# A change to a kernel

A Trainium2 kernel in raw Bass. Each change is traced through the code before it is run; then its result is given, and at the end why.

## The inputs

From the reference program:

~~~python
D_MODEL = 1024
BATCH = 1
SEQ = 256
DEPTH = 1
MLA_HEADS = 8
MLA_Q_RANK = 384
MLA_KV_RANK = 256
MLA_NOPE_DIM = 128
MLA_ROPE_DIM = 64
MLA_V_DIM = D_MODEL // MLA_HEADS
ROPE_THETA = 10000.0
Q_BLOCK = 128
DIL_GROUPS = ((128, 1), (512, 4), (2048, 16))
DIL_HEADS = 8
DIL_HEAD_DIM = D_MODEL // DIL_HEADS
N_DIL_HEADS = len(DIL_GROUPS) * DIL_HEADS
REL_BUCKETS = 32
REL_MAX_DIST = 1024
N_EXPERTS = 16
EC_CAPACITY_FACTOR = 2
D_FF_EXPERT = 2 * D_MODEL
N_BRANCHES = 2
NORM_EPS = 1e-6
NEG_INF = -1e30
COLS_DIL = len(DIL_GROUPS) * 3 * DIL_HEADS * DIL_HEAD_DIM
SPLIT_SIZES = (MLA_Q_RANK, MLA_KV_RANK, MLA_ROPE_DIM, COLS_DIL, N_BRANCHES * D_MODEL)
D_IN = sum(SPLIT_SIZES)
DEPTH_2 = 2
N_MIXERS = 2
N_SSD_LAYERS = (DEPTH_2 + N_MIXERS - 1) // N_MIXERS
N_LRU_LAYERS = DEPTH_2 // N_MIXERS
SSD_EXPAND = 2
SSD_D_INNER = SSD_EXPAND * D_MODEL
SSD_HEADDIM = 64
SSD_HEADS = SSD_D_INNER // SSD_HEADDIM
SSD_GROUPS = 4
SSD_HPG = SSD_HEADS // SSD_GROUPS
SSD_D_STATE = 128
def setup_inputs(seed=0):
    out = dict(first_inputs(seed))
    for name, value in second_inputs(seed + 1).items():
        if name != "x":
            out[name + "_2"] = value
    return out
def setup_inputs(seed=0):
    import zlib
    import numpy as np
    out = dict(_drawn_inputs(seed))
    spreads = {}
    factors = {'g_norm_mix': 6.433,
     'g_q_lat': 8.0,
     'g_kv_lat': 8.0,
     'g_norm_ffn': 3.61,
     'ssd_conv_b_2': 3.615,
     'lru_b_in_2': 2.698,
     'lru_conv_b_2': 2.911,
     'lru_b_gx_2': 26.328,
     'lru_b_ga_2': 46.653,
     'lru_b_out_2': 3.82,
     'ffn_conv_b_2': 4.27}
    for name, (base, spread) in spreads.items():
        noise = np.random.default_rng([zlib.crc32(name.encode()), seed]).standard_normal(out[name].shape)
        drawn = base * np.exp(spread * noise) if base else spread * noise
        out[name] = __import__('jax').numpy.asarray(drawn.astype(out[name].dtype))
    for name, factor in factors.items():
        out[name] = (out[name] * factor).astype(out[name].dtype)
    return out
~~~

## The kernel

This version passes the check below. Parts that the changes do not touch are left out, as marked.

~~~python
from contextlib import ExitStack
import numpy as np
import concourse.bass as bass
from concourse import mybir
ACT = mybir.ActivationFunctionType
ALU = mybir.AluOpType
AX = mybir.AxisListType
F32 = mybir.dt.float32
F32R = mybir.dt.float32r
BF16 = mybir.dt.bfloat16
I32 = mybir.dt.int32
SLAB = 2048
# ... lines 13 to 16 left out
LEAD = 3
SLABS_MIX = 81
SLABS_EXPERTS = 384
# ... lines 20 to 28 left out
SMALL = [
    ("c", 8), ("b_ada", 48), ("g_norm_mix", 8), ("g_q_lat", 3), ("g_kv_lat", 2),
# ... lines 31 to 66 left out
    def wait(self, sem, n=None):
        n = sem.n if n is None else n
        if n:
            self.items.append((sem, n))
# ... lines 71 to 81 left out
    def link(self):
        if self.last[1] is None:
            self.count(self.own)
        self.wait(self.last[1], self.last[3])
# ... lines 86 to 97 left out
def af(q, out, in_, func, sem=None, bias=0.0, scale=1.0, accum=None):
    if accum is None:
        q.do(lambda e: e.activation(out, in_, func, bias=bias, scale=scale), sem)
    else:
        q.do(lambda e: e.activation(out, in_, func, bias=bias, scale=scale, accum_out=accum), sem)
def tt(q, out, a, b, op, sem=None):
    q.do(lambda e: e.tensor_tensor(out, a, b, op), sem)
def ts(q, out, a, s, op, sem=None):
    q.do(lambda e: e.tensor_scalar(out, a, s, None, op), sem)
def ts2(q, out, a, s, op, s2, op2, sem=None):
    q.do(lambda e: e.tensor_scalar(out, a, s, s2, op, op2), sem)
def stt(q, out, a, s, b, op, op2, sem=None):
    q.do(lambda e: e.scalar_tensor_tensor(out, a, s, b, op, op2), sem)
# ... lines 111 to 124 left out
def slab_before(n):
    first = SLABS_MIX + SLABS_EXPERTS
    if n < SLABS_MIX:
        return n - SLOTS_MIX
    if n < first + 4:
# ... lines 130 to 148 left out
def plan(steps):
    out, chunks, need, loads = [], [], [], []
    chunk, floor = None, 0
    for st in steps:
        if st[0] == "w":
            _, recipe, width, fn = st
# ... lines 155 to 159 left out
            out.append(("w", chunk, chunk.used, width, fn))
# ... lines 161 to 190 left out
def cut(k, c, wait):
    at = (c.id % NSB) * CHUNK
    raw = k.w(k.slot_at[slot_of(c.slab)] + c.off, c.used)
    hi, lo = k.SH[:, at:at + c.used], k.SL[:, at:at + c.used]
# ... lines 195 to 197 left out
    af(k.act, hi, raw, ACT.Copy, k.hi_cut)
    value = k.hi_cut.n
    def rest():
        k.dve.wait(k.hi_cut, value)
        tt(k.dve, lo, raw, hi.bitcast(F32), ALU.subtract, k.lo_cut)
# ... lines 203 to 205 left out
    later(k, wait, rest) if wait else rest()
def cut_upto(k, at, end):
    while k.n_cut < min(len(k.chunks), end) and k.chunks[k.n_cut].floor <= at:
        cut(k, k.chunks[k.n_cut], LO_LATER if k.n_cut > at + 1 else 0)
        k.n_cut += 1
def later(k, steps, fn):
    k.due.append((k.clock + steps, fn))
# ... lines 213 to 219 left out
def run(k, steps):
    current = None
    for st in steps:
        if st[0] == "w":
            _, c, off, width, fn = st
            if current is not c:
                current = c
                cut_upto(k, c.id, c.id + 1 + AHEAD)
# ... lines 228 to 231 left out
            fn(k.SH[:, at:at + width], k.SL[:, at:at + width])
            if off + width == c.used:
                k.chunk_end[c.id] = k.pe.count(k.products)
        elif st[0] == "s":
            _, slab, fn = st
            s = slot_of(slab.slab)
            k.pe.wait(k.landed[s], k.slab_landed[slab.slab])
            fn(k.w(k.slot_at[s], SLAB))
            k.slab_used[slab.slab] = (k.products, k.pe.count(k.products))
            feed(k)
        elif st[0] == "open":
            k.act.wait(k.products)
            cut_upto(k, st[1], st[1] + AHEAD)
        else:
            st[1]()
def weave(steps, items, skip):
    places = [i for i, st in enumerate(steps) if st[0] == "w"][skip:]
    at = {}
    for j, item in enumerate(items):
        at.setdefault(places[(j * len(places)) // len(items)], []).append(item)
    out = []
    for i, st in enumerate(steps):
        out.append(st)
        out += at.get(i, [])
    return out
def mm3(k, out, hi, lo, xh, xl, first, last):
    mm(k.pe, out, hi, xh, first, False)
    mm(k.pe, out, hi, xl, False, False)
    mm(k.pe, out, lo, xh, False, last)
# ... lines 261 to 265 left out
def pair(k, halves, done, need=lambda act: None, width=128):
    state = {}
    def tile(h, i, n, act):
        def fn(hi, lo):
            if h == 0:
                if i == 0:
                    state["b"] = dense_bank(k)
                need(act)
            out = k.ps[state["b"]][0:width, h * 256:h * 256 + 256]
            mm3(k, out, hi, lo, k.AH[:, act, :], k.AL[:, act, :], i == 0, i == n - 1)
        return fn
    steps = []
    for h, parts in enumerate(halves):
        for i, (recipe, act) in enumerate(parts):
            steps.append(("w", recipe, width, tile(h, i, len(parts), act)))
    steps.append(("x", lambda: done(state["b"], k.pe.count(k.products))))
    return steps
def fan(k, pairs, dones, need, before):
    state = {}
    n = len(pairs[0][0])
    def tile(p, h, i):
        recipe, act = pairs[p][h][i]
        def fn(hi, lo):
            if i == 0 and h == 0:
                state[p] = dense_bank(k)
            if p == 0 and h == 0:
                need(act)
            out = k.ps[state[p]][:, h * 256:h * 256 + 256]
            mm3(k, out, hi, lo, k.AH[:, act, :], k.AL[:, act, :], i == 0 and h == 0, i == n - 1)
        return fn
    steps = []
    for i in range(n):
        steps.append(("x", before[i]))
        for p in range(len(pairs)):
            for h in range(len(pairs[p])):
                steps.append(("w", pairs[p][h][i][0], 128, tile(p, h, i)))
            if i == n - 1:
                steps.append(("x", lambda p=p: dones[p](state[p], k.pe.count(k.products))))
    return steps
def out_tiles(k, name, lead, acts, major, need, done):
    n = len(acts)
    def tile(o, i):
        def fn(hi, lo):
            b, s = o // 2, o % 2
            if i == 0 and s == 0:
                k.pe.wait(k.read[b])
            if o == 0:
                need(i)
            mm3(k, k.ps[b][:, 256 * s:256 * s + 256], hi, lo, k.AH[:, acts[i], :], k.AL[:, acts[i], :],
                i == 0 and s == 0, i == n - 1)
        return ("w", (name, lead, 128 * i, [(128 * o, 128)]), 128, fn)
    first = [[tile(o, i) for o in range(8)] for i in range(major)]
    rest = []
    for p in range(4):
        rest += [tile(o, i) for o in (2 * p, 2 * p + 1) for i in range(major, n)]
        rest.append(("x", lambda p=p: done(p, k.pe.count(k.products))))
    return first, rest
def token_pair(k, recipes, acts, done, need=lambda act: None):
    state = {}
    def tile(i):
        def fn(hi, lo):
            if i == 0:
                state["b"] = dense_bank(k)
            need(acts[i])
            for t in range(2):
                q = slice(t * 128, t * 128 + 128)
                xh, xl = k.AH[:, acts[i], q], k.AL[:, acts[i], q]
                out = k.ps[state["b"]][:, t * 256:t * 256 + 256]
                mm(k.pe, out, xh, hi, i == 0 and t == 0, False)
                mm(k.pe, out, xl, hi, False, False)
                mm(k.pe, out, xh, lo, False, i == len(recipes) - 1)
        return fn
    steps = [("w", recipe, 256, tile(i)) for i, recipe in enumerate(recipes)]
    steps.append(("x", lambda: done(state["b"], k.pe.count(k.products))))
    return steps
def split(k, t, dst, sem, scale=1.0, wait=0, then=None):
    hi, lo = k.AH[:, dst, :], k.AL[:, dst, :]
    af(k.act, hi, t, ACT.Copy, k.hi_split, scale=scale)
    value = k.hi_split.n
    def rest():
        k.dve.wait(k.hi_split, value)
        stt(k.dve, lo, t, scale, hi.bitcast(F32), ALU.mult, ALU.subtract, sem)
        if then is not None:
            then()
    later(k, wait, rest) if wait else rest()
def squares_of(k, p, src, last=3):
# ... lines 352 to 357 left out
    if p and p != last:
        k.dve.wait(k.squared)
        tt(k.dve, k.w(k.sqsum, 512), k.w(k.sqsum, 512), sq, ALU.add, k.sq_added)
# ... lines 361 to 375 left out
def root_sqrt(k, b, v, n, R):
    k.act.wait(k.products, v)
    af(k.act, R, k.ps[b][:, 0:256], ACT.Sqrt, k.read[b], bias=col(k, "eps"), scale=1.0 / n)
# ... lines 379 to 381 left out
def col(k, name, i=0, n=1):
    at = k.small + SMALL_AT[name] + i
    return k.w(at, n)
def mod(k, v, i=0, n=1):
    return k.w(k.mod + 8 * v + i, n)
# ... lines 387 to 390 left out
def setup(nc, ctx, small, stream):
# ... lines 392 to 396 left out
    k.stored, k.hi_cut, k.lo_cut, k.hi_split = [sem(n) for n in ("stored", "hi_cut", "lo_cut", "hi_split")]
    k.h_split, k.squared, k.sq_added, k.rooted = [sem(n) for n in ("h_split", "squared", "sq_added", "rooted")]
    k.ones_set, k.cond_set, k.mod_set, k.pos_set = [sem(n) for n in ("ones_set", "cond_set", "mod_set", "pos_set")]
# ... lines 400 to 404 left out
    k.gated, k.mix_split, k.x_set, k.shifted = [sem(n) for n in ("gated", "mix_split", "x_set", "shifted")]
# ... lines 406 to 415 left out
    k.read = [sem(f"bank_read{i}") for i in range(8)]
    k.landed = [sem(f"landed{i}") for i in range(SLOTS_EXPERTS)]
    k.SH, k.SL = sb("SH", [128, NSB * CHUNK], F32R), sb("SL", [128, NSB * CHUNK], F32R)
    k.AH, k.AL = sb("AH", [128, 16, 256], F32R), sb("AL", [128, 16, 256], F32R)
    k.size = (212800 - 4 * (2 * NSB * CHUNK + 2 * 4096)) // 4
    AR = sb("AR", [128, k.size], F32)
    k.ps = [ctx.enter_context(nc.psum_tensor(f"PS{i}", [128, 512], F32)) for i in range(8)]
# ... lines 423 to 429 left out
    k.small, k.ident_at, k.mod = alloc(N_SMALL), alloc(128), alloc(48)
# ... lines 431 to 446 left out
def bias_setup(k, positions, rel, const, x):
# ... lines 448 to 468 left out
    ts(dve, k.PK, k.PK, col(k, "threshold"), ALU.subtract, k.pos_set)
    d, r = k.w(k.scr, 96), k.w(k.scr + 96, 96)
    dve.wait(k.rel_in)
    tt(dve, d, u[:, 0:96], u[:, 96:192], ALU.subtract)
    dve.link()
    for p in range(3):
        cp(dve, k.table[p], d if p == 0 else r, k.table_set)
        dve.link()
        if p < 2:
            tt(dve, r, d if p == 0 else r, k.table[p], ALU.subtract)
# ... lines 479 to 482 left out
def bias_units(k):
    k.n_bias, k.bias_end, k.bias_wait = 0, [], []
    units = [(0, qt, c) for qt in range(2) for c in range(4)] + [(g, qt, 0) for g in (1, 2) for qt in range(2)]
    def unit(u):
        def fn():
            if u is not None:
                k.bias_wait.append(bias_steps(k, *u))
            if len(k.bias_wait) > 2 or u is None:
                bias_sum(k, *k.bias_wait.pop(0))
        return ("x", fn)
    return [unit(u) for u in units + [None] * 2]
def bias_steps(k, g, qt, c):
# ... lines 495 to 507 left out
        at = 32 * qt if g == 1 else 64 + 32 * qt
# ... lines 509 to 513 left out
    tt(k.dve, out, a, b, ALU.is_ge, k.steps_set)
    return buf, i, k.steps_set.n, g, qt, c, n
def bias_sum(k, buf, i, ready, g, qt, c, n):
    b = 4 + i % 2
    bank = k.ps[b]
    steps = buf.rearrange("p (k q) -> p k q", q=128)
# ... lines 520 to 528 left out
    at = k.z.BM + [0, 4096, 5120][g]
# ... lines 530 to 533 left out
    if g == 0:
# ... lines 535 to 537 left out
        tt(k.dve, dst, src, msk.unsqueeze(1).to_broadcast([128, 8, 4, 16]), ALU.add, k.read[b])
# ... lines 539 to 542 left out
def rotary(k):
    z, dve, act = k.z, k.dve, k.act
    ang, n = k.w(z.OB, 256), k.w(z.OB + 256, 256)
    k.COS, k.SIN = k.w(z.CS, 256), k.w(z.CS + 256, 256)
    magic = 12582912.0
    two_pi = 2.0 * np.pi
    c1 = 6.28125
    c2 = float(np.float32(np.round((two_pi - c1) * 2 ** 20) / 2 ** 20))
    c3 = float(np.float32(two_pi - c1 - c2))
    pi = 3.1415925
    dve.wait(k.pos_set)
    ts(dve, ang, k.PF, col(k, "inv_freq"), ALU.mult)
    dve.link()
    ts2(dve, n, ang, float(1.0 / two_pi), ALU.mult, magic, ALU.add)
    dve.link()
    ts(dve, n, n, magic, ALU.subtract)
    dve.link()
    for c in (c1, c2, c3):
        stt(dve, ang, n, -c, ang, ALU.mult, ALU.add)
        dve.link()
    ts2(dve, k.SIN, ang, pi, ALU.min, -pi, ALU.max, k.wave_set)
    ts(dve, ang, ang, float(np.pi / 2), ALU.add)
    dve.link()
    ts2(dve, n, ang, pi, ALU.is_gt, float(two_pi), ALU.mult)
    dve.link()
    tt(dve, ang, ang, n, ALU.subtract)
    dve.link()
    ts2(dve, k.COS, ang, pi, ALU.min, -pi, ALU.max, k.wave_set)
    act.wait(k.wave_set)
    af(act, k.SIN, k.SIN, ACT.Sin, k.sin_set)
    af(act, k.COS, k.COS, ACT.Sin, k.sin_set)
    act.wait(k.classes_in)
    af(act, k.classes, k.classes_raw, ACT.Copy, k.classes_set)
def rotary_sign(k):
    k.dve.wait(k.sin_set)
    ts(k.dve, k.SIN, k.SIN, col(k, "sign"), ALU.mult)
    k.dve.link()
def rotate(k, out):
    def done(b, v):
        t = k.w(k.scr + 512, 512)
        k.dve.wait(k.products, v)
        tt(k.dve, t[:, 0:256], k.ps[b][:, 0:256], k.COS, ALU.mult)
        tt(k.dve, t[:, 256:512], k.ps[b][:, 256:512], k.SIN, ALU.mult, k.read[b])
        k.dve.link()
        tt(k.dve, out, t[:, 0:256], t[:, 256:512], ALU.add, k.rope_set)
    return done
def attend(k, u):
    i = len(k.units)
    k.units.append(u)
# ... lines 592 to 594 left out
    S, T, O = k.ps[sb], k.ps[tb], k.ps[ob]
# ... lines 596 to 600 left out
    def scores():
# ... lines 602 to 612 left out
        else:
# ... lines 614 to 616 left out
            kr = k.w(z.KR, 256)[r, :]
# ... lines 618 to 622 left out
    def maxima():
        dve.wait(k.products, u.scored)
        if i >= 2:
            dve.wait(k.products, k.units[i - 2].turned)
        if dil:
            scale = 128.0 ** -0.5
# ... lines 629 to 633 left out
            stt(dve, P[:, 0:256], S[:, 0:256], scale, b0, ALU.mult, ALU.add)
            stt(dve, P[:, 256:384].rearrange("p (c k) -> p c k", c=2),
                S[:, 256:384].rearrange("p (c k) -> p c k", c=2), scale, b1, ALU.mult, ALU.add)
            stt(dve, P[:, 384:512].rearrange("p (c k) -> p c k", c=8),
                S[:, 384:512].rearrange("p (c k) -> p c k", c=8), scale, b2, ALU.mult, ALU.add, k.read[sb])
            dve.link()
            red(dve, nm[:, 0:1], P, ALU.max, k.maxed, negate=True)
        else:
            scale = 192.0 ** -0.5
            red(dve, nm, S[:, :].rearrange("p (t k) -> p t k", t=2), ALU.max, negate=True)
            dve.link()
            ts(dve, nm, nm, scale, ALU.mult, k.maxed)
        u.maxed = k.maxed.n
    def exps():
        act.wait(k.maxed, u.maxed)
        if dil:
            af(act, P, P, ACT.Exp, k.exps, bias=nm[:, 0:1], accum=den[:, 0:1])
        else:
            if i >= 2:
                act.wait(k.products, k.units[i - 2].turned)
            for a in range(2):
                c = slice(256 * a, 256 * a + 256)
                af(act, P[:, c], S[:, c], ACT.Exp, k.read[sb] if a else None, bias=nm[:, a:a + 1],
                   scale=192.0 ** -0.5, accum=den[:, a:a + 1])
    def divide():
# ... lines 659 to 663 left out
        else:
# ... lines 665 to 668 left out
            tt(dve, P3, P3, den.unsqueeze(2).to_broadcast([128, 2, 256]), ALU.mult, k.probs)
        u.probs = k.probs.n
    def turn():
# ... lines 672 to 678 left out
        if i >= 2:
            act.wait(k.products, k.units[i - 2].valued)
# ... lines 681 to 707 left out
def ada_third(k, third, cond):
    steps = []
    def slab(i):
        def fn(ap):
            if i == 0:
                k.pe.wait(k.cond_set)
                k.pe.wait(k.read[3])
            for j in range(4):
                mm(k.pe, k.ps[3][32 * j:32 * j + 32, :], cond[:, i:i + 1].to_broadcast([128, 32]),
                   ap[:, 512 * j:512 * j + 512], i == 0, i == 7)
        return fn
    for i in range(8):
        steps.append(("s", [(0, ("w_ada", (0,), 128 * i, [(2048 * third, SLAB)]))], slab(i)))
    def done():
        raw = k.w(k.sqsum, 512)
        k.dve.wait(k.products)
        cp(k.dve, raw, k.ps[3][:, :], k.read[3])
        k.pe.wait(k.read[3])
        k.pe.wait(k.const_in)
        k.pe.wait(k.read[7])
        for c in range(4):
            tr(k.pe, k.ps[7][:, 128 * c:128 * c + 128], raw[:, 128 * c:128 * c + 128], k.ident)
        k.pe.count(k.products)
        dst = k.w(k.mod + 16 * third, 16).rearrange("p (j c) -> p c j", c=4)
        src = k.ps[7][:, :].rearrange("p (c j r) -> p c j r", c=4, r=32)[:, :, :, 0]
        b = col(k, "b_ada", 16 * third, 16).rearrange("p (j c) -> p c j", c=4)
        k.dve.wait(k.products)
        tt(k.dve, dst, src, b, ALU.add, k.read[7])
        k.mod_read7 = k.read[7].n
    steps.append(("x", done))
    return steps
def first_mix(k, positions, rel, const, x):
    z = k.z = State()
    z.BM, z.DB, z.P, z.QN, z.KN = k.alloc(5376), [k.alloc(4608), k.alloc(4608)], k.alloc(2048), k.alloc(2048), k.alloc(2048)
    z.QR, z.VM, z.KR, z.CS, z.OB = k.alloc(1024), k.alloc(2048), k.alloc(256), k.alloc(512), k.alloc(2048)
    k.dense = [0, 1, 2]
    pe, act, dve = k.pe, k.act, k.dve
    k.attended, k.units = {}, []
    cond = k.w(k.misc + 352, 8)
    act.wait(k.small_in)
    af(act, cond, col(k, "c", 0, 8), ACT.Silu, k.cond_set)
    bias_setup(k, positions, rel, const, x)
    units = bias_units(k)
    XR = [k.w(z.DB[1] + 256 * i, 256) for i in range(8)]
    def x_sums():
        k.act.wait(k.x_in)
        for p in range(4):
            squares_of(k, p, k.w(k.X + 512 * p, 512))
        sum_squares(k, 6)
    def x_root():
        root(k, 6, k.sq_summed, 1024, k.R)
        dve.wait(k.rooted)
        dve.wait(k.x_in)
        for i in range(8):
# ... lines 762 to 796 stand in the diff
    def latent(at, n):
        def done(b, v):
            act.wait(k.products, v)
# ... lines 800 to 807 stand in the diff
        at, n, dst, g, b = lat[j]
        sq = k.w(k.sq, 768)
        for m in range(3):
            act.wait(k.read[m], k.latent_read[m])
        if j:
            act.wait(k.products, sums[0])
        af(act, sq[:, 0:256 * n], k.w(at, 256 * n), ACT.Square, k.squared)
        pe.wait(k.squared)
        pe.wait(k.read[b])
        for i in range(n):
            mm(pe, k.ps[b][:, 0:256], k.ones, sq[:, 256 * i:256 * i + 256], i == 0, i == n - 1)
        sums[j] = pe.count(k.products)
    def latent_tile(j, i):
        at, n, dst, g, b = lat[j]
        t = k.w(at + 256 * i, 256)
        dve.wait(k.rooted)
        for m in range(3):
            dve.wait(k.read[m], k.latent_read[m])
        stt(dve, t, t, col(k, g, i), RL[j], ALU.mult, ALU.mult, k.scaled)
        act.wait(k.scaled)
        split(k, t, dst + i, k.latent_split)
    lat_work = [("x", lambda: latent_sums(0)), ("x", lambda: latent_sums(1))]
    lat_work += [("x", lambda j=j: root(k, lat[j][4], sums[j], 128 * lat[j][1], RL[j])) for j in range(2)]
    lat_work += [("x", lambda j=j, i=i: latent_tile(j, i)) for j in range(2) for i in range(lat[j][1])]
    dil_read = {}
    def dil_steps(c):
        db = z.DB[c % 2]
        def evac(at):
            def done(b, v):
                act.wait(k.products, v)
                if c >= 2 and at == db:
                    act.wait(k.products, k.dil_valued[2 * c - 3])
                af(act, k.w(at, 512), k.ps[b][:, :], ACT.Copy, k.read[b])
                dil_read[c] = [k.read[j].n for j in range(3)]
            return done
        out = []
        for g in range(3):
            for part in range(2):
                c0 = 704 + (g * 3 + part) * 1024 + 256 * c
                out.append(pair(k, [tile([(c0, 128)]), tile([(c0 + 128, 128)])], evac(db + 1536 * g + 512 * part)))
            c0 = 704 + (g * 3 + 2) * 1024 + 256 * c
            out.append(token_pair(k, [win(i, [(c0, 256)]) for i in range(8)], list(range(8)), evac(db + 1536 * g + 1024)))
# ... lines 850 to 865 left out
    for h in range(0, 8, 2):
        up.append(pair(k, [[(uq(i, [(192 * (h + s), 128)]), 8 + i) for i in range(3)] for s in range(2)],
                       up_done(flat(z.QN + 256 * h)), lat_ready))
    for h in range(0, 8, 2):
        c0, c1 = 192 * h + 128, 192 * (h + 1) + 128
        cols = [[(c0, 64), (c1, 64)], [(c0 + 32, 32), (c0, 32), (c1 + 32, 32), (c1, 32)]]
        up.append(pair(k, [[(uq(i, cols[s]), 8 + i) for i in range(3)] for s in range(2)],
                       rotate(k, k.w(z.QR + 128 * h, 256)), lat_ready))
    for h in range(0, 8, 2):
        up.append(pair(k, [[(ukv(i, [(256 * (h + s), 128)]), 11 + i) for i in range(2)] for s in range(2)],
                       up_done(flat(z.KN + 256 * h)), lat_ready))
    for h in range(0, 8, 2):
        def vm(b, h=h):
            dst = k.w(z.VM, 2048).rearrange("p (t c) -> p t c", t=2)[:, :, 128 * h:128 * h + 256]
            return dst, k.ps[b][:, :].rearrange("p (t c) -> p t c", t=2)
        up.append(token_pair(k, [ukv(i, [(256 * h + 128, 128), (256 * h + 384, 128)]) for i in range(2)],
                             [11, 12], up_done(vm), lat_ready))
    def gate_done(d):
        def done(b, v):
            t = k.w(k.scr + 512 * (d % 2), 512)
            oa, ob = k.w(z.QN + 256 * d, 256), k.w(z.OB + 256 * d, 256)
            act.wait(k.products, v)
            act.wait(k.gated)
            af(act, t, k.ps[b][:, :], ACT.Tanh, k.read[b], scale=0.5)
            tanh = k.read[b].n
            def mix():
                dve.wait(k.read[b], tanh)
                dve.wait(k.read[7], k.attended["mla", d])
                dve.wait(k.read[7], k.attended["dil", d])
                stt(dve, oa, t[:, 0:256], 1.0, oa, ALU.add, ALU.mult)
                stt(dve, ob, t[:, 256:512], 1.0, ob, ALU.add, ALU.mult)
                dve.link()
                tt(dve, oa, oa, ob, ALU.add, k.gated)
                act.wait(k.gated)
                split(k, oa, 8 + d, k.mix_split, 0.5)
            later(k, 2, mix)
        return done
    gates = [pair(k, [tile([(9920 + 128 * d, 128)]), tile([(10944 + 128 * d, 128)])], gate_done(d)) for d in range(8)]
    k.dil_valued = {}
    def dil_ready(c):
        def need():
            for j in range(3):
                pe.wait(k.read[j], dil_read[c][j])
        return need
    def mla_ready():
        for j in range(3):
            pe.wait(k.read[j], up_read[0][j])
        pe.wait(k.rope_set)
    dil = [[Unit("dil", h, t, dil_ready(c)) for h in (2 * c, 2 * c + 1) for t in range(2)]
           for c in range(4)]
# ... lines 916 to 923 stand in the diff
        body += ([begin(dil[0][i // 2])] if i < 8 else []) + up[i] + up[i + 1]
    plan2 = [dil[1][0], mla[0], dil[1][1], mla[1], dil[1][2], mla[2], dil[1][3], mla[3], None]
    plan3 = [dil[2][0], mla[4], dil[2][1], mla[5], dil[2][2], mla[6], dil[2][3], mla[7], None]
    plan4 = [dil[3][0], dil[3][1], dil[3][2], dil[3][3], None, None, None, None]
    for groups, units_ in ((chunk[2], plan2), (chunk[3], plan3), (gates, plan4)):
        for g, u in zip(groups, units_):
            body += ([begin(u)] if u is not None else []) + g
    thirds = ada_third(k, 1, cond) + ada_third(k, 2, cond)
    return steps + weave(body, thirds, 40)
def out_proj(k):
    pe, act, dve = k.pe, k.act, k.dve
    def open_slots():
        k.open_slots = SLOTS_EXPERTS
        k.zone_read = k.pe.count(k.products)
        k.slot_at += [k.zone + SLAB * i for i in range(SLOTS_EXPERTS - SLOTS_MIX)]
        feed(k)
    def done_of(p):
        def done(b, v):
            dve.wait(k.products, v)
            dve.wait(k.read[7], k.mod_read7)
            for s in range(2):
                d = 2 * p + s
                stt(dve, k.xt[d], k.ps[b][:, 256 * s:256 * s + 256], mod(k, 2, d), k.xt[d], ALU.mult, ALU.add,
                    k.read[b] if s else None)
            act.wait(k.read[b])
            squares_of(k, p, k.w(k.X + 512 * p, 512))
        return done
    def ready(i):
        pe.wait(k.mix_split, i - 7)
    steps = []
    for p in range(4):
        halves = [[(("w_out", (0,), 128 * i, [(128 * (2 * p + s), 128)]), 8 + i) for i in range(8)] for s in range(2)]
        st = pair(k, halves, done_of(p), ready)
        if p == 0:
            st.insert(8, ("x", open_slots))
        steps += st
    return steps
def router(k):
    pe, act, dve = k.pe, k.act, k.dve
    T = k.ps[6]
    work = k.w(k.HB, 256)
    H2 = [k.w(k.YE + 256 * i, 256) for i in range(8)]
    G = k.w(k.misc + 366, 8)
    sum_squares(k, 6)
    dve.wait(k.read[7], k.mod_read7)
    stt(dve, G, mod(k, 4, 0, 8), 1.0, col(k, "g_norm_ffn", 0, 8), ALU.add, ALU.mult)
    root(k, 6, k.sq_summed, 1024, k.R)
    dve.wait(k.rooted)
    L = k.ps[0]
    pe.wait(k.read[0])
    base = k.h2_set.n
    for i in range(8):
        if i >= 4:
            dve.wait(k.h2_set, base + i - 3)
        stt(dve, k.t[i % 4], k.xt[i], G[:, i:i + 1], k.R, ALU.mult, ALU.mult, k.shifted)
        act.wait(k.shifted)
        if i == 0:
            act.wait(k.mix_split)
        af(act, H2[i], k.t[i % 4], ACT.Identity, k.h2_set, bias=mod(k, 3, i))
        pe.wait(k.h2_set)
        mm(pe, L[0:16, 0:256], col(k, "w_router", 16 * i, 16), H2[i], i == 0, i == 7)
    pe.count(k.products)
    hi = lambda t, f, n=128: k.SH[:, t * 1024 + f:t * 1024 + f + n]
    lo = lambda t, f, n=128: k.SL[:, t * 1024 + f:t * 1024 + f + n]
    lt = work[0:16, :]
    dve.wait(k.products)
    cp(dve, lt, L[0:16, 0:256], k.read[0])
# ... lines 991 to 1010 left out
    for t in range(2):
        af(act, ex[:, 16 * t:16 * t + 16], T[:, 16 * t:16 * t + 16], ACT.Exp, k.read[6] if t else None,
           bias=nm[:, t:t + 1], accum=den[:, t:t + 1])
    for t, f, b, v in turned:
        act.wait(k.products, v)
        af(act, hi(t, 512 * f, 512), k.ps[b][:, :], ACT.Copy, k.token_hi)
# ... lines 1017 to 1019 left out
    tt(dve, aff.rearrange("p (t e) -> p t e", t=2), ex.rearrange("p (t e) -> p t e", t=2),
# ... lines 1021 to 1037 left out
    dve.do(lambda e: e.tensor_tensor_scan(cum, mask, mask, 0.0, ALU.add, ALU.max))
    dve.link()
    tt(dve, classed(lt), natural(cum), natural(mask), ALU.mult, k.ranked)
# ... lines 1041 to 1044 left out
    for j, (t, f, b, v) in enumerate(turned):
        dve.wait(k.token_hi, j + 1)
        tt(dve, lo(t, 512 * f, 512), k.ps[b][:, :], hi(t, 512 * f, 512).bitcast(F32), ALU.subtract, k.read[b])
    sid = st[:, 8:40]
    dve.wait(k.products)
    ts(dve, sid, T[:, 0:32], 1.0, ALU.subtract, k.read[6])
    dve.link()
    sel = k.SH[:, 2048:3072]
    iota = col(k, "iota", 0, 32).unsqueeze(1).to_broadcast([128, 32, 32])
    tt(dve, sel.rearrange("p (e s) -> p e s", s=32), iota, sid.unsqueeze(2).to_broadcast([128, 32, 32]), ALU.is_equal,
       k.selected)
    dve.link()
    tt(dve, k.w(k.SG, 1024).rearrange("p (e s) -> p e s", s=32), sel.bitcast(F32).rearrange("p (e s) -> p e s", s=32),
       aff.unsqueeze(2).to_broadcast([128, 32, 32]), ALU.mult, k.gates_set)
    pe.wait(k.selected)
    for d in range(8):
# ... lines 1061 to 1063 left out
        for t in range(2):
            for part in (hi, lo):
# ... lines 1066 to 1075 left out
def expert(k, e):
# ... lines 1077 to 1081 left out
    steps = []
# ... lines 1083 to 1092 left out
    def product(b, i):
        def fn(ap):
            if i == 0:
                pe.wait(k.read[b])
            if e == 0:
                pe.wait(*k.xe_read[i])
            for j in range(4):
                mm(pe, k.ps[b][32 * j:32 * j + 32, :], k.w(k.XE + 512 * i + 32 * e, 32), ap[:, 512 * j:512 * j + 512],
                   i == 0, i == 7)
        return fn
    def hidden():
# ... lines 1104 to 1109 left out
        tt(dve, gate, gate, k.ps[5][:, :], ALU.mult, k.read[5])
# ... lines 1111 to 1118 left out
    def down(d, c):
        def fn(ap):
            if c == 0:
                pe.wait(k.read[6])
                pe.wait(k.read[7])
            for j in range(4):
                mm(pe, Y[32 * j:32 * j + 32, :], hT[:, 128 * c + 32 * j:128 * c + 32 * j + 32],
                   ap[:, 512 * j:512 * j + 512], c == 0, c == 3)
        return fn
    def down_done(d):
        def fn():
            act.wait(k.products)
            af(act, ye[:, 512 * d:512 * d + 512], Y[:, :], ACT.Copy, k.read[7])
            pe.wait(k.read[7])
            for t in range(4 * d, 4 * d + 4):
                if e == 0 and t % 2 == 0:
                    pe.wait(k.read[t // 2])
                if e == 0 and t == 0:
                    pe.wait(k.read[6], k.st_read)
                mm(pe, k.ps[t // 2][:, 256 * (t % 2):256 * (t % 2) + 256], ye[:, 128 * t:128 * t + 128], ST,
                   e == 0 and t % 2 == 0, e == 15)
            pe.count(k.products)
        return fn
# ... lines 1142 to 1160 left out
    at = k.zone + (SLOTS_SECOND - SLOTS_MIX) * SLAB
# ... lines 1162 to 1169 left out
def enter_second(k, const):
# ... lines 1171 to 1174 left out
    for d in range(8):
        b, s = d // 2, d % 2
        stt(k.dve, k.xt[d], k.ps[b][:, 256 * s:256 * s + 256], mod(k, 5, d), k.xt[d], ALU.mult, ALU.add,
# ... lines 1178 to 1184 left out
def lo_of_x(k, name, layer, d):
    k.dve.wait(k.hi_split, k.hi_of[d])
    stt(k.dve, k.AL[:, d, :], k.xt[d], col(k, name, 8 * layer + d), k.AH[:, d, :].bitcast(F32), ALU.mult,
        ALU.subtract, k.h_split)
def hi_of_x(k, name, layer, d):
    af(k.act, k.AH[:, d, :], k.xt[d], ACT.Identity, k.hi_split, scale=col(k, name, 8 * layer + d))
    k.hi_of[d] = k.hi_split.n
    if d % 2:
        squares_of(k, d // 2, k.w(k.X + 256 * (d - 1), 512))
def begin_layer(k, pre, layer, tile):
    k.hi_of = {}
    def fn(i):
        def before():
            if i == 0:
                k.h_base = k.h_split.n
            for d in (range(LEAD + 1) if i == 0 else [i + LEAD]):
                if d < 8:
                    tile(d)
                    hi_of_x(k, pre, layer, d)
                if 0 < d < 9:
                    lo_of_x(k, pre, layer, d - 1)
        return before
    return [fn(i) for i in range(8)]
def x_ready(k):
    return lambda i: k.pe.wait(k.h_split, k.h_base + i + 1)
def natural_tile(k):
    def tile(d):
        n = k.w(k.z2.XS + 256 * d, 256)
        stt(k.dve, n, k.xt[d], col(k, "g_final", d), k.R, ALU.mult, ALU.mult, k.scaled)
        k.act.wait(k.scaled)
        af(k.act, natural(k.xt[d]), classed(n), ACT.Copy, k.x_set)
        k.act.wait(k.x_set)
    return tile
def add_tile(k, post, layer, src, last=False):
    def tile(d):
        t = k.t[d % 4]
        stt(k.dve, t, src(d), col(k, post, 8 * layer + d), k.R, ALU.mult, ALU.mult, k.read[d // 2] if d % 2 else None)
        k.dve.link()
        tt(k.dve, k.xt[d], k.xt[d], t, ALU.add, k.x_set)
        if not last:
            k.act.wait(k.x_set)
# ... lines 1226 to 1241 left out
def scale_bank(k, b, v, U):
    k.dve.wait(k.products, v)
    k.dve.wait(k.rooted)
    tt(k.dve, U.rearrange("p (s t) -> p s t", s=2), k.ps[b][:, :].rearrange("p (s t) -> p s t", s=2),
       k.R.unsqueeze(1).to_broadcast([128, 2, 256]), ALU.mult, k.read[b])
    return k.read[b], k.read[b].n
def first_tap(k, V, U, w, bias):
    af(k.act, V, U, ACT.Identity, k.tap0, bias=bias, scale=w)
def taps(k, V, U, width, w_of):
    k.dve.wait(k.tap0)
    for s in range(1, width):
        for i in range(2):
            if s > 1:
                k.dve.wait(k.convolved, k.convolved.n - 1)
            stt(k.dve, V[i][:, s:256], U[i][:, 0:256 - s], w_of(width - 1 - s, i), V[i][:, s:256], ALU.mult, ALU.add,
                k.convolved)
    return k.convolved.n
def softplus(k, x, n, at):
# ... lines 1260 to 1264 left out
    tt(dve, e, x, e, ALU.min, k.dt_set)
# ... lines 1266 to 1268 left out
    ts(dve, z, e, 2.0, ALU.add)
# ... lines 1270 to 1272 left out
    tt(dve, z, e, z, ALU.mult)
    dve.link()
    tt(dve, e, z, z, ALU.mult)
    dve.link()
    i = 15
    ts2(dve, q, e, 1.0 / i, ALU.mult, 1.0 / (i - 2), ALU.add)
    for i in range(11, 0, -2):
        dve.link()
        tt(dve, q, q, e, ALU.mult)
        dve.link()
        ts(dve, q, q, 1.0 / i, ALU.add)
    dve.link()
    tt(dve, q, q, z, ALU.mult)
    dve.link()
    stt(dve, x, q, 2.0, p, ALU.mult, ALU.add)
    dve.link()
def ssd_dt(k, scratch):
# ... lines 1290 to 1292 left out
    def done(b, v):
        raw = k.w(z.SC, 256)[0:32, :]
        def scale():
            dve.wait(k.products, v)
            dve.wait(k.rooted)
            tt(dve, raw, k.ps[b][0:32, 0:256], k.R[0:32, :], ALU.mult, k.read[b])
# ... lines 1299 to 1309 left out
        later(k, 4, scale)
    def math(v):
        dve.wait(k.products, v)
        bias = col(k, "ssd_dt_bias_2", 0, 32).unsqueeze(1).to_broadcast([128, 2, 32])
        tt(dve, two(k.dtT), two(T[:, 0:64]), bias, ALU.add, k.read[6])
# ... lines 1315 to 1317 left out
        af(act, a, col(k, "ssd_a_log_2", 0, 32), ACT.Exp, k.da_set)
        softplus(k, k.dtT, 64, z.SC + 256)
        dve.wait(k.da_set)
        stt(dve, two(k.daT), two(k.dtT), -1.0, a.unsqueeze(1).to_broadcast([128, 2, 32]), ALU.mult, ALU.mult, k.da_set)
        later(k, 8, sums)
    def sums():
# ... lines 1324 to 1337 left out
        tt(dve, k.cross, k.colT[:, 64:96], k.colT[:, 0:32], ALU.subtract)
# ... lines 1339 to 1351 left out
def ssd_xbc(k, dst, column, delay, after=None):
    def done(b, v):
# ... lines 1354 to 1357 left out
        def scale():
            k.dve.wait(k.convolved)
            sem, value = scale_bank(k, b, v, U)
            def tap():
                k.act.wait(sem, value)
                for s in range(2):
                    first_tap(k, dst[s], halves[s], col(k, "ssd_conv_w_2", 72 + column + s),
                              col(k, "ssd_conv_b_2", column + s))
            later(k, 3, tap)
            later(k, 5, rest)
        def rest():
            value = taps(k, dst, halves, 4, lambda j, s: col(k, "ssd_conv_w_2", 24 * j + column + s))
# ... lines 1370 to 1377 left out
        if delay:
            later(k, delay, scale)
        else:
            scale()
    return done
def ssd_cb(k, g):
# ... lines 1384 to 1392 left out
    def mask():
# ... lines 1394 to 1397 left out
        tt(dve, ends(CB), ends(bank[:, 0:384]), tri, ALU.mult)
# ... lines 1399 to 1401 left out
def ssd_xdt(k, q):
# ... lines 1403 to 1411 left out
    def scale():
# ... lines 1413 to 1415 left out
        tt(dve, out, T.rearrange("p (t h c) -> p t h c", t=2, h=4), dt, ALU.mult, k.read[b])
        k.xdt_read[q // 2] = k.read[b].n
    later(k, 3, scale)
def ssd_y(k, m, scratch):
# ... lines 1420 to 1424 left out
    S = {h: k.w(z.SC + 384 * (h % 6), 384) for h in heads}
    rows = {h: k.w(z.CSB + 2048 * (g % 2) + 256 * (h % 8), 256) for h in heads}
    v = {}
    def cap():
        dve.wait(k.cs_in[g % 2], 16 * (g // 2 + 1))
        dve.wait(k.products, k.y_end[m - 3] if m >= 3 else 0)
        for h in heads:
            sums = k.colT[:, 0:64].rearrange("p (t h) -> p t h", t=2)[:, :, h:h + 1].to_broadcast([128, 2, 128])
            tt(dve, S[h].rearrange("p (i l) -> p i l", i=3)[:, 0:3:2, :], rows[h].rearrange("p (t l) -> p t l", t=2),
               sums, ALU.min, k.capped)
        v["capped"] = k.capped.n
    def decay():
        act.wait(k.capped, v["capped"])
        for h in heads:
            af(act, S[h][:, 128:256], rows[h][:, 128:256], ACT.Exp, k.decayed, bias=k.cross[:, h:h + 1])
            af(act, S[h][:, 0:128], S[h][:, 0:128], ACT.Exp, k.decayed, bias=k.neg[:, h:h + 1])
            af(act, S[h][:, 256:384], S[h][:, 256:384], ACT.Exp, k.decayed, bias=k.neg[:, 32 + h:33 + h])
# ... lines 1442 to 1444 left out
    def score():
# ... lines 1446 to 1448 left out
        for h in heads:
            tt(dve, S[h], S[h], cb, ALU.mult, k.scored)
# ... lines 1451 to 1461 left out
    def add():
        dve.wait(k.products, k.y_end[m])
        stt(dve, x, x, col(k, "ssd_d_2", m), bank[:, 0:256], ALU.mult, ALU.add, k.read[b])
# ... lines 1465 to 1469 left out
    later(k, 24, add)
def ssd_z(k, q):
    def done(b, v):
# ... lines 1473 to 1478 left out
        def silu():
# ... lines 1480 to 1482 left out
            def gate():
# ... lines 1484 to 1486 left out
                tt(k.dve, x, x, U, ALU.mult, k.gained)
# ... lines 1488 to 1491 left out
def ssd_group(k, g):
# ... lines 1493 to 1501 left out
    def tile(i):
        x = k.w(z.XS + 256 * i, 256)
        dve.wait(k.rooted)
        stt(dve, x, x, col(k, "ssd_norm_2", i), R, ALU.mult, ALU.mult, k.scaled)
        value = k.scaled.n
        def to_hi():
            act.wait(k.scaled, value)
            if i >= 8:
                act.wait(k.products, k.z_end)
            split(k, x, (i + 8) % 16, k.g_split, wait=2, then=lambda: k.g_ready.update({i: k.g_split.n}))
        later(k, 2, to_hi)
# ... lines 1513 to 1516 left out
def ssd(k, scratch, tile_of_x, z):
# ... lines 1518 to 1521 left out
    at = z.DT
# ... lines 1523 to 1527 left out
    steps = [("x", begin)]
# ... lines 1529 to 1532 left out
    steps += fan(k, [pairs(4096), pairs(4352), pairs(4608)],
# ... lines 1534 to 1536 left out
    steps += pair(k, pairs(4864), ssd_xbc(k, C(2), 22, 8))
    steps += pair(k, [tile(5120, 32)], ssd_dt(k, scratch), width=32)
    x_steps = []
    for q in range(0, 16, 2):
        x_steps += pair(k, pairs(2048 + 128 * q), ssd_xbc(k, X(q), q, 0))
# ... lines 1542 to 1545 left out
    for q in range(0, 16, 2):
        z_steps += pair(k, pairs(128 * q), ssd_z(k, q))
# ... lines 1548 to 1550 left out
    first, rest = out_tiles(k, "ssd_w_out_2", (0,), acts, 8, lambda i: k.pe.wait(k.g_split, k.g_ready[i]),
# ... lines 1552 to 1555 left out
    z_steps += sum(first, [])
    z_steps = at_tiles(z_steps, {w: [("x", lambda g=g: ssd_group(k, g))] for g, w in enumerate((51, 83, 115, 147))})
    return steps + z_steps + rest
# ... lines 1559 to 1566 left out
def lru(k, tile_of_x, z):
# ... lines 1568 to 1577 left out
    def columns_set():
        ts(dve, hb, col(k, "lru_b_gx_2", 0, 20), 0.5, ALU.mult)
        ts(dve, hl, col(k, "lru_lambda_2", 0, 10), -1.0, ALU.mult)
# ... lines 1581 to 1585 left out
    def xbr(i, delay):
        def done(b, v):
# ... lines 1588 to 1591 left out
            def scale():
                sem, value = scale_bank(k, b, v, U)
                def tap():
                    act.wait(sem, value)
                    for s in range(2):
                        af(act, halves[s], halves[s], ACT.Identity, k.hidden, bias=col(k, "lru_b_in_2", 10 + i + s))
                    for s in range(2):
                        act.wait(k.hidden, k.hidden.n - 1 + s)
                        first_tap(k, xb[i + s], halves[s], col(k, "lru_conv_w_2", 30 + i + s), col(k, "lru_conv_b_2", i + s))
                later(k, 3, tap)
                later(k, 7, rest)
            def rest():
                value = taps(k, xb[i:i + 2], halves, 4, lambda j, s: col(k, "lru_conv_w_2", 10 * j + i + s))
# ... lines 1605 to 1612 left out
            if delay:
                later(k, delay, scale)
            else:
                scale()
        return done
    def gate(i):
        b = i % 2
        def product(which):
            def fn(hi, lo):
                if which == 0:
                    pe.wait(k.read[b])
                    pe.wait(k.act_split, xb_split[i])
                a = 8 + i % 8
                mm3(k, k.ps[b][:, 256 * which:256 * which + 256], hi, lo, k.AH[:, a, :], k.AL[:, a, :], True, True)
            return fn
        def done():
            v = gate_end[i] = pe.count(k.products)
            t = k.w(k.scr + 512 * b, 512)
            def gates():
# ... lines 1632 to 1635 left out
                af(act, t[:, 0:256], k.ps[b][:, 0:256], ACT.Tanh, None, bias=hb[:, i:i + 1], scale=0.5)
                af(act, t[:, 256:512], k.ps[b][:, 256:512], ACT.Tanh, k.read[b], bias=hb[:, 10 + i:11 + i], scale=0.5)
                act.wait(k.read[b])
                af(act, A[i], t[:, 256:512], ACT.Exp, k.lru_gates, bias=hl[:, i:i + 1], scale=hl[:, i:i + 1])
                af(act, t[:, 256:512], t[:, 256:512], ACT.Tanh, k.lru_gates, bias=nl[:, i:i + 1], scale=nl[:, i:i + 1])
                gate_in[i] = k.lru_gates.n
            def combine():
                dve.wait(k.lru_gates, gate_in[i])
                tt(dve, V[i], A[i], A[i], ALU.mult)
                stt(dve, xb[i], t[:, 0:256], 1.0, xb[i], ALU.add, ALU.mult)
                dve.link()
                stt(dve, V[i], V[i], 1.0, t[:, 256:512], ALU.add, ALU.mult, k.lru_b)
# ... lines 1648 to 1651 left out
    def scan(half):
# ... lines 1653 to 1656 left out
        def run_scan(i):
            dve.wait(k.lru_h, value)
            stt(dve, xb[i], xb[i], 0.5, V[i], ALU.mult, ALU.mult)
            dve.link()
            dve.do(lambda q: q.tensor_tensor_scan(V[i], A[i], xb[i], 0.0, ALU.mult, ALU.add), k.scored)
# ... lines 1662 to 1664 left out
    def ybr(i):
        def done(b, v):
# ... lines 1667 to 1670 left out
            def gelu():
                act.wait(sem, value)
                for s in range(2):
                    af(act, U[:, 256 * s:256 * s + 256], U[:, 256 * s:256 * s + 256], ACT.Gelu_apprx_tanh, k.act_out,
                       bias=col(k, "lru_b_in_2", i + s))
                value2 = k.act_out.n
                def product():
                    dve.wait(k.act_out, value2)
                    dve.wait(k.scored, h_set[i + 1])
                    tt(dve, U, U, k.w(z.V + 256 * i, 512), ALU.mult, k.gained)
# ... lines 1681 to 1691 left out
    def m_done(p, v):
        act.wait(k.products, v)
        for s in range(2):
            af(act, k.w(z.M + 512 * p + 256 * s, 256), k.ps[p][:, 256 * s:256 * s + 256], ACT.Identity, k.m_set,
               bias=col(k, "lru_b_out_2", 2 * p + s))
        act.wait(k.m_set)
        squares_of(k, p, k.w(z.M + 512 * p, 512))
    steps = [("x", begin)]
    steps += fan(k, [pairs(1280 + 256 * i) for i in range(3)], [xbr(0, 15), xbr(2, 17), xbr(4, 19)], x_ready(k),
# ... lines 1701 to 1703 left out
    body = pair(k, pairs(2048), xbr(6, 8)) + pair(k, pairs(2304), xbr(8, 0))
    for i in range(5):
        body += pair(k, pairs(256 * i), ybr(2 * i))
    at = {27 + 5 * i: gate(i) for i in range(10)}
    at[57] = [("x", lambda: scan(0))] + at[57]
    at[79] = [("x", lambda: scan(1))]
    steps += at_tiles(body, at)
    first, rest = out_tiles(k, "lru_w_out_2", (0,), slot, 5,
                            lambda i: pe.wait(k.act_split, y_ready[i]), m_done)
    return steps + sum(first, []) + rest
def ffn(k, layer, tile_of_x, z):
# ... lines 1715 to 1717 left out
    def up_done(i, delay):
        def done(b, v):
            U, F = k.w(z.U + 512 * (i % 4), 512), k.w(z.F + 512 * (i % 4), 512)
            u, f = [U[:, 0:256], U[:, 256:512]], [F[:, 0:256], F[:, 256:512]]
            def scale():
                sem, value = scale_bank(k, b, v, U)
                def tap():
# ... lines 1725 to 1727 left out
                    for s in range(2):
                        first_tap(k, f[s], u[s], col(k, "ffn_conv_w_2", (3 * layer + 2) * 64 + i + 32 * s),
                                  col(k, "ffn_conv_b_2", 64 * layer + i + 32 * s))
                later(k, 3, tap)
                later(k, 6, rest)
            def rest():
                value = taps(k, f, u, 3, lambda j, s: col(k, "ffn_conv_w_2", (3 * layer + j) * 64 + i + 32 * s))
                def gelu():
# ... lines 1736 to 1738 left out
                    def product():
                        dve.wait(k.act_out, value2)
                        tt(dve, f[0], f[0], f[1], ALU.mult, k.gained)
# ... lines 1742 to 1751 left out
            if delay:
                later(k, delay, scale)
            else:
                scale()
# ... lines 1756 to 1758 left out
    first, rest = out_tiles(k, "ffn_w_down_2", (layer,), [8 + i % 8 for i in range(32)], 28,
                            lambda i: pe.wait(k.act_split, ready[i]), squares_done(k))
    down = [c + [("x", lambda i=i: down_end.update({i: pe.count(k.products)}))] for i, c in enumerate(first)]
    pairs = [[up(128 * i), up(4096 + 128 * i)] for i in range(32)]
    steps = [("x", begin)]
    steps += fan(k, pairs[0:3], [up_done(i, 15 + 2 * i) for i in range(3)], x_ready(k),
                 begin_layer(k, "norm_ffn_pre_2", layer, tile_of_x))
    steps.append(("x", lambda: pre_root(k, 3)))
    for i in range(3, 32):
        steps += pair(k, pairs[i], up_done(i, 8 if i == 3 else 0))
        if i >= 6:
            steps += down.pop(0)
    return steps + sum(down, []) + rest
# ... lines 1772 to 1775 left out
    steps = [("barrier",), ("x", lambda: enter_second(k, const))]
# ... lines 1777 to 1792 left out
        steps = first_mix(k, positions, rel, const, x) + out_proj(k) + [("x", lambda: router(k))]
        steps += experts(k) + second(k, const, scratch, out)
        steps, k.chunks, k.loads = plan(steps)
# ... lines 1796 to 1869 left out
        for at, (name, lead, row, cols) in parts:
# ... lines 1871 to 1891 left out
~~~

## The check

Each version is built for the chip and then run in the instruction-level simulator with its race detector on. The run must end, and the outputs must be finite and agree with the reference within bounds. A version can fail by a data race, a semaphore race, a deadlock, NaN or inf, wrong values, a read of memory that it has not written, or a refusal by the build. The simulator fills memory that was never written with NaN and refuses most reads of bytes that still belong to an earlier tile. The race detector takes semaphore waits and drains, with what follows from them, as order. Queue order serves between TensorE's matmuls and transposes, except in the row-tile case below; on another engine it does not order a compute instruction's write after an earlier compute instruction's read, whatever the distance. It also counts as data races, when nothing orders them, two engines on one PSUM bank and 32-partition quadrant, reads included; two matmuls from different row tiles of one tiling mode into one bank and quadrant; and two Pool instructions in which different Q7 cores both read or both write the same 16 partitions, the cores being counted from each operand's start partition. A wait on an engine's compute instruction covers its earlier compute instructions. Most reads of SBUF or PSUM bytes last written under another tensor's name are refused, padding included.

## Change 1, to the kernel above

~~~diff
--- before.py
+++ after.py
@@ -762,35 +762,39 @@
             tt(dve, XR[i], k.xt[i], k.R, ALU.mult, k.scaled)
     third = ada_third(k, 0, cond)
     steps = [("x", x_sums), units[0]]
-    at = {0: units[1:2], 1: [("x", x_root)] + units[2:3], 2: [("x", lambda: rotary(k))], 3: units[3:4],
-          4: units[4:5], 5: units[5:6], 6: units[6:7]}
+    at = {0: units[1:2], 1: [("x", x_root)], 2: [("x", lambda: rotary(k))], 3: units[2:3], 4: units[3:4]}
     for i, st in enumerate(third):
         steps += [st] + at.get(i, [])
-    rest = units[7:]
+    rest = units[4:]
     G = k.w(k.misc + 366, 8)
-    def h1():
-        dve.wait(k.read[7], k.mod_read7)
-        stt(dve, G, mod(k, 1, 0, 8), 1.0, col(k, "g_norm_mix", 0, 8), ALU.add, ALU.mult, k.mod_set)
-        dve.wait(k.mod_set)
-        act.wait(k.mod_set)
-        k.h_base = k.h_split.n
-        for i in range(8):
-            hi, lo = k.AH[:, i, :], k.AL[:, i, :]
-            af(act, hi, XR[i], ACT.Identity, k.hi_split, bias=mod(k, 0, i), scale=G[:, i:i + 1])
-            ts2(dve, k.t[i % 4], XR[i], G[:, i:i + 1], ALU.mult, mod(k, 0, i), ALU.add)
-            dve.link()
-            dve.wait(k.hi_split)
-            tt(dve, lo, k.t[i % 4], hi.bitcast(F32), ALU.subtract, k.h_split)
-            if i == 1:
-                cut_upto(k, 0, 1)
-    steps.append(("x", h1))
+    def h_tile(i):
+        if i == 0:
+            dve.wait(k.read[7], k.mod_read7)
+            stt(dve, G, mod(k, 1, 0, 8), 1.0, col(k, "g_norm_mix", 0, 8), ALU.add, ALU.mult, k.mod_set)
+            dve.wait(k.mod_set)
+            act.wait(k.mod_set)
+            k.h_base = k.h_split.n
+            k.hi_of = {}
+        af(act, k.AH[:, i, :], XR[i], ACT.Identity, k.hi_split, bias=mod(k, 0, i), scale=G[:, i:i + 1])
+        k.hi_of[i] = k.hi_split.n
+        ts2(dve, k.t[i % 4], XR[i], G[:, i:i + 1], ALU.mult, mod(k, 0, i), ALU.add)
+    def h_rest(i):
+        dve.wait(k.hi_split, k.hi_of[i])
+        tt(dve, k.AL[:, i, :], k.t[i % 4], k.AH[:, i, :].bitcast(F32), ALU.subtract, k.h_split)
+    def before(i):
+        def fn():
+            for j in (range(LEAD + 1) if i == 0 else [i + LEAD]):
+                if j < 8:
+                    h_tile(j)
+                if 0 < j < 9:
+                    h_rest(j - 1)
+            if i == 2:
+                rotary_sign(k)
+        return fn
     def h_ready(i):
         pe.wait(k.h_split, k.h_base + i + 1)
     win = lambda i, cols: ("w_in", (0,), 128 * i, cols)
     tile = lambda cols: [(win(i, cols), i) for i in range(8)]
-    first = pair(k, [tile([(640, 64), (640, 64)]), tile([(672, 32), (640, 32), (672, 32), (640, 32)])],
-                 rotate(k, k.w(z.KR, 256)), h_ready)
-    first.insert(8, ("x", lambda: rotary_sign(k)))
     L = z.P
     RL = [k.R, k.w(L + 1280, 256)]
     lat = [(L, 3, 8, "g_q_lat", 6), (L + 768, 2, 11, "g_kv_lat", 7)]
@@ -800,8 +804,9 @@
             af(act, k.w(at, n), k.ps[b][:, 0:n], ACT.Copy, k.read[b])
             k.latent_read = [k.read[j].n for j in range(3)]
         return done
-    first += pair(k, [tile([(0, 128)]), tile([(128, 128)])], latent(L, 512))
-    first += pair(k, [tile([(256, 128)]), tile([(384, 128)])], latent(L + 512, 512))
+    first = fan(k, [[tile([(640, 64), (640, 64)]), tile([(672, 32), (640, 32), (672, 32), (640, 32)])],
+                    [tile([(0, 128)]), tile([(128, 128)])], [tile([(256, 128)]), tile([(384, 128)])]],
+                [rotate(k, k.w(z.KR, 256)), latent(L, 512), latent(L + 512, 512)], h_ready, [before(i) for i in range(8)])
     first += pair(k, [tile([(512, 128)])], latent(L + 1024, 256))
     sums = [0, 0]
     def latent_sums(j):
@@ -916,8 +921,7 @@
     mla = [Unit("mla", h, None, mla_ready) for h in range(8)]
     begin = lambda u: ("x", lambda: attend(k, u))
     first += sum(chunk[0] + chunk[1], [])
-    n = 24
-    first = weave(first[:n], rest[:3], 1) + weave(first[n:8 * n], rest[3:], 1) + first[8 * n:]
+    first = weave(first, rest, 24)
     first = weave(first, lat_work, 80)
     body = list(first)
     for i in range(0, 16, 2):
~~~

### Trace

1. The diff, in order.
 - Hunk 1a: bias units move. Unit 0 stays ahead of the first ada third and units 1 to 3 inside it, and `rest = units[4:]` holds ten items. Banks 4 and 5, `k.z.BM` and the step buffers are touched.
 - Hunk 1b: `h1` becomes `h_tile`, `h_rest` and `before`. Touched are AH/AL slots 0..7, `k.t[0..3]`, XR, `hi_split`, `h_split` and `mod_set`. The `dve.link()` and `cut_upto(k, 0, 1)` leave; `rotary_sign` moves into `before(2)`.
 - Hunks 1c and 2: three `pair` groups become one `fan` over dense banks 0, 1, 2.
 - Hunk 3: the bias items are woven over all of `first` after 24 tiles.

2. Fan and PSUM. Each p takes one bank at i=0, h=0, so rotate gets the first dense bank and the two latent groups the next two. The start flag is `i == 0 and h == 0`. The first matmul clears the bank's bits; the h=1 matmul at i=0 then meets clear bits in columns 256..511 and overwrites. The Trainium skill's PSUM page gives exactly this idiom for groups in disjoint columns. At i=1..7 both halves accumulate. The width is 128 for all six recipes, and `fan` uses `[:, ...]`, so the shapes agree.

3. Operand readiness for PE. At i, p=0, h=0, `h_ready(i)` waits for `h_split` at base+i+1. `before(0)` sets `k.h_base` and emits tiles 0..3 and rests 0..2. `before(1)` emits tile 4 and rest 3; `before(4)` emits tile 7 and rest 6; `before(5)` has j=8, so only rest 7. `before(6)` has j=9 and emits nothing. All eight rests exist, and rest i is emitted before step i. Every wait looks at an earlier emission, so no cycle appears here.

4. Is the moved `rotary_sign` early enough? It runs in `before(2)`, waits for `sin_set` and links. `rotate`'s done runs after the last i=7 tile of p=0. The order holds. The latent dones each refresh `k.latent_read`, and the last refresh still follows `latent(L + 1024, 256)`.

5. XR lies in `z.DB[1]` words 0..2047. Chunk 1's evacuation into `DB[1]` waits for PE products. PE had waited for `h_split` at base+8, and that count covers the DVE reads of XR. The `hi_split` waits before those DVE instructions cover the ACT reads. This reuse is closed.

6. The removed `cut_upto(k, 0, 1)`. The first "w" step calls `cut_upto(k, c.id, c.id + 1 + AHEAD)` itself, so chunk 0 is still cut before use. The fan has 48 tiles of 128, as the three pairs had, so the width total is unchanged. The plan's inner lines are left out.

7. Bias placement. `first` has 48+8+240 = 296 tiles. Ten items fall at 24 + 272j/10: 24, 51, 78, ... 268. The last flush precedes `body`, where attention reads BM. The new late items overlap chunk 1 (tiles 176..295), while the old ones ended around chunk 0. Where `buf` lives is left out (lines 495 to 507), so no conclusion is drawn.

8. Now the DVE stream of `before(0)`, with T for the `ts2` of `h_tile` and R for the `tt` of `h_rest`: T0, T1, R0, T2, R1, T3, R2. Then `before(1)`: T4, R3. Then T5, R4, and so on. T(i) writes `k.t[i % 4]` without a semaphore, and R(i) reads `k.t[i % 4]`.

9. Does anything order T0's write of `k.t[0]` before R0's read? The only wait in front of R0 is `dve.wait(k.hi_split, k.hi_of[i])`. It is met by ACT's `af` into AH[0]. That `af` reads XR, G and mod, and had waited only for `mod_set`, counted before T0. Nothing on ACT follows from T0. The old line between them was `dve.link()`, which waited on the `ts2`; it is gone. T1 stands between T0 and R0. The skill's VectorE page says one intervening DVE op removed the stale read as measured, but it still treats a same-engine read-after-write as needing a semaphore. The kernel's own `taps` uses `dve.wait(k.convolved, k.convolved.n - 1)` for a dependency at distance two.

10. Does anything order R0's read of `k.t[0]` before T4's write of it? R0 increments `h_split`. The printed waiter is PE in `h_ready`. For DVE to learn of R0 it would need a wait that descends from R0's `h_split` count, directly or through that PE work, or from a later DVE compute instruction's count, or a drain. Between R0 and T4 DVE waits for `hi_split` values for tiles 1 and 2, both from ACT instructions independent of R0. Up to six weight tiles also lie between, where cuts may add `dve.wait(k.hi_cut, value)`. The ACT cut copies of fresh SH slots need landed slabs. A PE dependence through slot reuse would need chunks already consumed, and lines 195 to 197 are left out. With the first six tiles consumed only after `before(0)`, reuse of a chunk slot before T4 is unlikely. The old loop had a link after each `ts2`, which covered every earlier `tt`. Under the check's rule, queue order on DVE does not order a write after an earlier read at any distance, so T4 against R0 is a race.

11. A counterweight. In `rotary`, `ts2(dve, k.SIN, ang, ...)` reads `ang` and the next `ts(dve, ang, ang, ...)` overwrites it with no visible wait. Either the hidden lines of the queue class (71 to 81 and 86 to 97) supply some order, or this shape is tolerated. It weakens certainty, yet the explicit `link` calls elsewhere would be pointless if every instruction were ordered automatically. The stated rule therefore stands against the new pair.

12. The other reuses are T5 against R1, T6 against R2, T7 against R3. Later ones may gain cover from cuts that wait for PE products, but T4 comes first. Values would likely stay right, since DVE streams in order with ops between, so the detector would report before any numeric fault.

13. Weighing. The fan's accumulation, `h_ready`, the rotary sign and XR reuse hold. The late bias buffers stay open on unseen lines. The lost `dve.link()` leaves both the read of `k.t[0]` after its write and its reuse four tiles later without a wait. The forecast is a data race on `k.t[0]` in the first steps of the fan.

Verdict before the run: it fails with a data race (chance of passing: 23 in 100).

### Result

The version failed with a data race.

~~~text
RaceCondition: Single-core race (core 0)
READ(AR) without proper synchronization with prior op WRITE(AR) which is DVE instruction #43, but this READ is only synchronized with DVE instructions through #42.
Prior Instruction I-4326 : DVE TensorScalarPtr wait:S[mod_set]>=1 out=[dt.float32@AR_set+5029:[[38864, 128], [1, 256]]] in=[dt.float32@AR_set+22181:[[38864, 128], [1, 256]], dt.float32@AR_set+1691:[[38864, 128], [1, 1]], dt.float32@AR_set+1277:[[38864, 128], [1, 1]]] op0=AluOpType.mult reverse0=False op1=AluOpType.add reverse1=False apply_transpose=False is_tensor_scalar_addr=False is_scalar_tensor_tensor=False is_tensor_tensor_scan=False negate_second_output=False 
Current Instruction I-4329 : DVE TensorTensor wait:S[hi_split]>=1 out=[dt.float32r@AL_set:[[4096, 128], [1, 256]]] in=[dt.float32@AR_set+5029:[[38864, 128], [1, 256]], dt.float32@AH_set:[[4096, 128], [1, 256]]] op=AluOpType.subtract  update:S[h_split]++1
~~~

## Trying a fix

Steps 9 and 10 found this fault. DVE write #43, I-4326, is the `ts2` of tile 0; I-4329 is the `tt` reading AR offset 5029, synchronized only through #42. Restoring `dve.link()` after `ts2` orders this read and later reuse of `k.t[i % 4]`.

~~~diff
--- before.py
+++ after.py
@@ -779,4 +779,5 @@
         k.hi_of[i] = k.hi_split.n
         ts2(dve, k.t[i % 4], XR[i], G[:, i:i + 1], ALU.mult, mod(k, 0, i), ALU.add)
+        dve.link()
     def h_rest(i):
         dve.wait(k.hi_split, k.hi_of[i])
~~~

Each link makes the next DVE instruction wait for its `ts2`, so every rest sees its tile. The link after tile 3 follows the read of tile 0 and is waited for before tile 4 writes; tiles 5 to 7 follow the same pattern. The wait names an earlier DVE instruction and adds no cycle or storage. The main remaining risk is the bias items that now overlap chunk 1, since their buffers are set in left-out lines. Chance of passing: 77 in 100.

The patched version passed the check.

The run confirms that the restored `dve.link()` cures the reported fault; the patched version was not run on a chip. The fan, the moved `rotary_sign` and the new bias placement stay. The link adds more order than needed: tile 1 waits for tile 0 although they use different buffers. A semaphore on the `ts2`, with its saved count waited for in `h_rest`, would be another place.

## Why change 1 failed

The deciding rule is the check's: only waits and drains, with what follows from them, count as order between these Vector instructions. The old loop met it with `dve.link()` between the `ts2` and the `tt`.

On a chip, the Trainium skill's VectorE page reports that one intervening DVE op removed the stale read when measured. In the failing version every rest has such an op between it and its `ts2`, so likely only the checker objects, though the page says AWS's compiler still wants a semaphore.

The trace in hindsight. The forecast was right. Step 9 decided it, and it holds: the reported pair is the one that it names. The try credits step 10 with this fault as well, but that step concerns the reuse of the buffer, which is another pair.

Step 10's reuse, tile 4's write of `k.t[0]` after rest 0's read, was not reached by the failing run, and the step rested partly on left-out cut lines. The patched version orders it: the link after tile 3 is waited for by rest 2, tile 3 stands after rest 0 in the queue, and tile 4 follows rest 2. Step 11's counterexample in `rotary` is not explained by the printed lines, but those lines also stand in versions that pass. Step 7's doubt over the late bias buffers rested on left-out lines; the patched version keeps that placement and passes.

To carry over. When a loop on the Vector engine is split into a producing and a consuming function and its `link()` goes, check that a wait or a drain in front of each consumer still covers its producer, a wait by a link, by a count that the producer or a later compute instruction of the same engine raises, or by a count of another engine that had itself waited for one of these, and that each reuse of a buffer is ordered after its last read. A wait on another engine's parallel result does not cover it.
